# A change to a kernel

A Trainium2 kernel in Tile. Each change is traced through the code before it is run; then its result is given, and at the end why.

## The inputs

From the reference program:

~~~python
D_MODEL = 1024
BATCH = 1
SEQ = 1024
DEPTH = 1
CHUNK = 64
LEFT_CHUNKS = 8
BAND = (LEFT_CHUNKS + 1) * CHUNK
ATT_HEADS = 8
ATT_HEAD_DIM = 64
ATT_WIDTH = ATT_HEADS * ATT_HEAD_DIM
MAX_REL_DIST = 128
SGU_CHUNK = 128
SGU_GROUPS = 4
SGU_WIDTH = 512
SGU_GROUP_DIM = SGU_WIDTH // SGU_GROUPS
N_BRANCHES = 2
IN_WIDTH = 3 * ATT_WIDTH + 2 * SGU_WIDTH + N_BRANCHES * D_MODEL
D_FF = -(-(8 * D_MODEL) // (3 * 256)) * 256
EPS = 1e-6
_first_inputs = first_inputs
_narrow_inputs = first_inputs
D_PLE = 256
M_HEADS = 4
M_HEAD_DIM = 128
M_WIDTH = M_HEADS * M_HEAD_DIM
M_CONV = 5
M_CHUNK = 64
N_GATE = 4 * M_HEADS
A_HEADS = 8
A_KV_HEADS = 2
A_HEAD_DIM = 64
A_WIDTH = A_HEADS * A_HEAD_DIM
A_KV_WIDTH = A_KV_HEADS * A_HEAD_DIM
A_GROUP = A_HEADS // A_KV_HEADS
WINDOW = 128
A_BLOCK = 128
MIX_WIDTH = M_WIDTH + A_WIDTH
IN_WIDTH_2 = 4 * M_WIDTH + N_GATE + A_WIDTH + 2 * A_KV_WIDTH
D_FF_2 = ((-(-8 * D_MODEL // 3) + 255) // 256) * 256
ALPHA = (2 * DEPTH) ** 0.25
KW = 16
def setup_inputs(seed=0):
    out = dict(first_inputs(seed))
    for name, value in second_inputs(seed + 1).items():
        if name != "x":
            out[name + "_2"] = value
    for name, value in third_inputs(seed + 2).items():
        if name != "x":
            out[name + "_3"] = value
    return out
def setup_inputs(seed=0):
    import zlib
    import numpy as np
    out = dict(_drawn_inputs(seed))
    spreads = {}
    factors = {'conv_b_2': 35.832}
    for name, (base, spread) in spreads.items():
        noise = np.random.default_rng([zlib.crc32(name.encode()), seed]).standard_normal(out[name].shape)
        drawn = base * np.exp(spread * noise) if base else spread * noise
        out[name] = __import__('jax').numpy.asarray(drawn.astype(out[name].dtype))
    for name, factor in factors.items():
        out[name] = (out[name] * factor).astype(out[name].dtype)
    return out
~~~

## The kernel

This version passes the check below. Parts that the changes do not touch are left out, as marked.

~~~python
import math
from contextlib import ExitStack
import numpy as np
import concourse.bass as bass
import concourse.tile as tile
from concourse import mybir
from concourse._compat import with_exitstack
F32 = mybir.dt.float32
F32R = mybir.dt.float32r
AF = mybir.ActivationFunctionType
ALU = mybir.AluOpType
AX = mybir.AxisListType
PSUM = bass.MemoryType.PSUM
DRAM = bass.MemoryType.DRAM
P = 128
S = 1024
D = 1024
NT = S // P
KD = D // P
HS = S // 2
F_TILES = 2816 // P
LAST = 4
BIG = 1e30
EPS = 1e-6
@with_exitstack
def kernel_body(ctx: ExitStack, tc: tile.TileContext, a, out, blocks=(1, 2, 3)):
    nc = tc.nc
    mm = nc.tensor.matmul
    act = nc.scalar.activation
    stt = nc.vector.scalar_tensor_tensor
    tt = nc.vector.tensor_tensor
    ts = nc.vector.tensor_scalar
    def pool(name, bufs=1, space=None, side=None, c=ctx):
        kw = {} if space is None else {"space": space}
        if side:
            kw["side"] = side
        if space is not DRAM:
            kw["reuse_waits"] = "tile"
        return c.enter_context(tc.tile_pool(name=name, bufs=bufs, **kw))
    def f(ap):
        return ap.bitcast(F32)
    def row_bcast(src, n, off=0):
        return bass.AP(tensor=src.tensor, offset=src.offset + off, ap=[[0, P], [1, n]])
# ... lines 44 to 47 left out
    sq_c = const.tile([P, 4, P], F32, name="sq_c")
    nc.scalar.dma_start(sq_c, a["squares"])
    ident = sq_c[:, 0]
    mhalf = const.tile([P, 1], F32, name="mhalf")
    nc.vector.memset(mhalf, -0.5)
    eps_c = const.tile([P, 1], F32, name="eps_c")
    nc.vector.memset(eps_c, EPS)
    cols = const.tile([P, a["cols"].shape[1]], F32, name="cols")
    nc.scalar.dma_start(cols, a["cols"])
    COL = a["col_at"]
    half = const.tile([P, COL["halved"]], F32, name="half")
    nc.vector.tensor_scalar(out=half, in0=cols[:, 0:COL["halved"]], scalar1=0.5, scalar2=None, op0=ALU.mult)
    def col(name, i, src=None):
        o = COL[name] + i
        return (cols if src is None else src)[:, o:o + 1]
    def weight(src, pl=wp, bufs=4):
        raw = wp.tile([P, 1024], F32, name="w_raw", tag="w_raw", bufs=2)
        nc.sync.dma_start(raw, src)
        hi = pl.tile([P, 1024], F32R, name="w_hi", tag="w_hi", bufs=bufs)
        lo = pl.tile([P, 1024], F32R, name="w_lo", tag="w_lo", bufs=bufs)
        nc.vector.tensor_copy(hi, raw)
        nc.gpsimd.tensor_tensor(out=lo, in0=raw, in1=f(hi), op=ALU.subtract)
        return hi, lo
    def mm3(out_, terms, start=True, stop=True):
        n = len(terms)
        for i, ((lh, ll), (rh, rl)) in enumerate(terms):
            mm(out_, lh, rh, start=start and i == 0, stop=False)
            mm(out_, lh, rl, start=False, stop=False)
            mm(out_, ll, rh, start=False, stop=stop and i == n - 1)
    lane, turn = ["any"], [0]
    def mmtile(tag=None, bufs=2, shape=(P, 512)):
        if tag is None:
            tag = lane[0]
            if tag == "any":
                turn[0] += 1
                tag = ("mm", "mf", "mm")[turn[0] % 3]
            bufs = {"mm": 2, "mf": 1, "co": 3}[tag]
            if tag == "co":
                return pl_s[0].tile(list(shape), F32, name=tag, tag=tag, bufs=bufs)
        return ps.tile(list(shape), F32, name=tag, tag=tag, bufs=bufs)
    class on:
        def __init__(self, name):
            self.name = name
        def __enter__(self):
            self.old, lane[0] = lane[0], self.name
        def __exit__(self, *_):
            lane[0] = self.old
    def kslice(w, k, n=P):
        return tuple(t[:, k * n:(k + 1) * n] for t in w)
    def xslice(x, k, c0, c1):
        return tuple(t[:, k, c0:c1] for t in x)
    def fm(w, xh, nk=KD, k0=0, pt=None, start=True, stop=True):
        pt = mmtile() if pt is None else pt
        mm3(pt, [(kslice(w, k0 + k), xslice(xh, k, 0, HS)) for k in range(nk)], start, stop)
        return pt
    def split(hi, lo, src, scale=1.0, bias=None, eng=nc.vector):
        if bias is None:
            act(out=hi, in_=src, func=AF.Copy, scale=scale)
            if scale == 1.0:
                eng.tensor_tensor(out=lo, in0=src, in1=f(hi), op=ALU.subtract)
            else:
                stt(out=lo, in0=src, scalar=scale, in1=f(hi), op0=ALU.mult, op1=ALU.subtract)
        else:
            act(out=hi, in_=src, func=AF.Identity, bias=bias)
            stt(out=lo, in0=src, scalar=bias, in1=f(hi), op0=ALU.add, op1=ALU.subtract)
    def rstd_of(pl, ssum, n, eps, tag="rstd"):
        r = pl.tile([P, 1], F32, name=tag, tag=tag, bufs=4)
        ts(out=r, in0=ssum, scalar1=1.0 / n, scalar2=eps, op0=ALU.mult, op1=ALU.add)
        nc.gpsimd.tensor_tensor(out=r, in0=r, in1=mhalf, op=ALU.pow)
        return r
    def to_fm(xn, x_fm, t, nk=KD):
        hi, lo = x_fm[t // 4]
        c0 = (t % 4) * P
        for g in range(0, nk, 4):
            pt = mmtile("tr", 2)
            for j in range(4):
                nc.tensor.transpose(pt[:, j * P:(j + 1) * P], xn[:, (g + j) * P:(g + j + 1) * P], ident)
            pv = pt.rearrange("p (a b) -> p a b", a=4)
            split(hi[:, g:g + 4, c0:c0 + P], lo[:, g:g + 4, c0:c0 + P], pv)
    def rms_rows(pl, xt, gain, dst, tag="junk"):
        junk = pl.tile([P, D], F32, name="junk", tag=tag, bufs=1)
        ssum = pl.tile([P, 1], F32, name="ssum", tag="ssum", bufs=4)
        act(out=junk, in_=xt, func=AF.Square, accum_out=ssum)
        r = rstd_of(pl, ssum, D, EPS)
        stt(out=dst, in0=xt, scalar=r, in1=gain, op0=ALU.mult, op1=ALU.mult)
    class Staged:
        def __init__(self, *stages):
            self.stages, self.at, self.items = stages, 0, []
        def __call__(self, *item):
            if item:
                self.items.append(item)
            for k in range(len(self.stages) - 1, -1, -1):
                if 0 <= self.at - k < len(self.items):
                    self.stages[k](*self.items[self.at - k])
            self.at += 1
        def flush(self):
            for _ in self.stages[1:]:
                self()
    class FM:
        def __init__(self, parts):
            self.at = [(p_, j) for p_ in parts for j in range(p_.shape[1])]
        def __getitem__(self, idx):
            p_, k, c = idx
            if isinstance(k, slice):
                part, j = self.at[k.start]
                return part[p_, j:j + k.stop - k.start, c]
            part, j = self.at[k]
            return part[p_, j, c]
    def four(t):
        return t.rearrange("p (k c) -> p k c", c=HS)
    def fm_half(unit, tag):
        return tuple(FM([four(unit(f"{tag}{j}{g}")) for g in range(2)]) for j in range(2))
    def units(pl, n, tag="unit"):
        def unit(name):
            return pl.tile([P, 2048], F32R, name=name, tag=tag, bufs=n)
        return unit
    def same(dst, src, hf):
        return dst[:, hf * HS:(hf + 1) * HS], src
    def to_grid(dst, src, hf):
        d = dst.rearrange("p (c r) -> p c r", r=16)[:, :, 8 * hf:8 * hf + 8]
        return d, src.rearrange("p (r c) -> p c r", r=8)
    def same_rev(dst, src, hf):
        return dst[:, (1 - hf) * HS:(2 - hf) * HS], src[:, ::-1]
    def to_grid_rev(dst, src, hf):
        d, s = to_grid(dst, src, 1 - hf)
        return d, s[:, ::-1, ::-1]
    def heads_q(dst, src, hf, bias=None, view=same, eng=nc.vector):
        for h in range(2):
            o = 64 * h
            hi, sv = view(dst[o:o + 64, h], src[o:o + 64], hf)
            lo, _ = view(dst[64 - o:128 - o, h], src[o:o + 64], hf)
            split(hi, lo, sv, bias=None if bias is None else bias[o:o + 64], eng=eng)
    def heads_k(dst, dlo, src, hf, bias=None, view=same, dup=False):
        for h in range(2):
            o = 64 * h
            b = None if bias is None else bias[o:o + 64]
            hi, sv = view(dst[o:o + 64, h], src[o:o + 64], hf)
            if b is None:
                act(out=hi, in_=sv, func=AF.Copy)
            else:
                act(out=hi, in_=sv, func=AF.Identity, bias=b)
            other = view(dst[64 - o:128 - o, h], src[o:o + 64], hf)[0]
            if dup:
                nc.scalar.copy(other, hi)
            else:
                nc.gpsimd.tensor_copy(other, hi)
            for q in range(2) if dup else (h,):
                d, _ = view(dlo[64 * q:64 * q + 64, h] if dup else dlo[o:o + 64], src[o:o + 64], hf)
                if b is None:
                    tt(out=d, in0=sv, in1=f(hi), op=ALU.subtract)
                else:
                    stt(out=d, in0=sv, scalar=b, in1=f(hi), op0=ALU.add, op1=ALU.subtract)
    def heads_v(dst, vt, nb=NT):
        for g in range(0, nb, 4):
            pt = mmtile("tr", 2)
            for j in range(4):
                nc.tensor.transpose(pt[:, j * P:(j + 1) * P], vt[:, (g + j) * P:(g + j + 1) * P], ident)
            pv = pt.rearrange("p (b h d) -> p h b d", b=4, h=2)
            split(dst[:, :, g:g + 4, 0:64], dst[:, :, g:g + 4, 64:128], pv)
    def attend(*args, **kw):
        for _ in attend_steps(*args, **kw):
            pass
    def attend_steps(pl, qs, qh, ks, kl, vs, bias_of, blocks_of, dst_of, smax=640, sink=None,
               act_norm=False, deep=False, rev=False):
        extra = 1 if sink is not None else 0
        for u in range(NT // 2):
# ... lines 214 to 216 left out
            if not act_norm:
                pth, ptl = (pl.tile([P, nb, 2 * P], F32R, name=n, tag=n, bufs=1) for n in ("pth", "ptl"))
            else:
                pth, ptl = (wp.tile([P, nb, 2 * P], F32R, name=n, tag=n, bufs=4) for n in ("w_hi", "w_lo"))
            for z in range(2):
# ... lines 222 to 226 left out
                sp = pl_s[0].tile([P, np_, 512], F32, name="sp", tag="sp", bufs=(3 if deep else 2) if smax < 512 else 1)
# ... lines 228 to 234 left out
                st = pl.tile([P, smax + extra], F32, name="st", tag="st", bufs=3 if act_norm else 2)
                nmax = pl.tile([P, 1], F32, name="nmax", tag="nmax", bufs=4)
# ... lines 237 to 243 left out
                ssum = pl.tile([P, 1], F32, name="ssum", tag="ssum", bufs=4)
# ... lines 245 to 259 left out
            pv = mmtile("mm", 2)[:, :2 * P] if deep else pl_s[0].tile([P, 2 * P], F32, name="pv", tag="pv", bufs=1)
# ... lines 261 to 269 left out
            part = pl.tile([64, 2 * P], F32, name="part", tag="part", bufs=1)
# ... lines 271 to 278 left out
    def ffn(pl, x_fm, acc, w_in, w_out, before_last, done, group=2):
        pend = None
        def up(fi):
            at = tuple(pl.tile([P, S], F32R, name=f"act_{j}", tag=f"act_{j}", bufs=4) for j in ("hi", "lo"))
            wg, wu = weight(w_in[fi]), weight(w_in[F_TILES + fi])
            for hf in range(2):
                g = fm(wg, x_fm[hf])
                u = fm(wu, x_fm[hf])
                sg = pl.tile([P, HS], F32, name="sg", tag="sg", bufs=1)
# ... lines 288 to 293 left out
        def down(fis, ats, done=None):
            ws = [weight(w_out[fi]) for fi in fis]
            for t in range(NT):
                for n in range(2):
                    pt = mmtile()
                    mm3(pt, [(tuple(x[:, t * P:(t + 1) * P] for x in at), kslice(w, n, 512))
                             for at, w in zip(ats, ws)])
                    h = acc[t][:, n * 512:(n + 1) * 512]
                    tt(out=h, in0=h, in1=pt, op=ALU.add)
                if done:
                    done(t)
# ... lines 305 to 316 left out
    def tm(x_fm, t, ws, c0=0, n=512, nk=2, width=512, pt=None, start=True, stop=True, k0=0):
        pt = mmtile() if pt is None else pt
        hi, lo = x_fm[t // 4]
        r = slice((t % 4) * P, (t % 4 + 1) * P)
        terms = []
        for j, w in enumerate(ws):
            for k in range(nk):
                kk = k0 + j * nk + k
                terms.append(((hi[:, kk, r], lo[:, kk, r]),
                              tuple(x[:, k * width + c0:k * width + c0 + n] for x in w)))
        mm3(pt[:, :n], terms, start, stop)
        return pt
    def block1(x_src, begin, finish):
# ... lines 330 to 332 left out
        def new_fm(tag):
            return [fm_half(unit, f"{tag}{hf}") for hf in range(2)]
# ... lines 335 to 337 left out
        attT = rp.tile([P, 4, S], F32, name="attT")
        with ExitStack() as c:
            np1 = pool("norm1", c=c)
            gain = np1.tile([P, D], F32, name="gain")
            for t in range(NT):
                xt = np1.tile([P, D], F32, name="xt", tag="xt", bufs=4)
# ... lines 344 to 346 left out
                xn = np1.tile([P, D], F32, name="xn", tag="xn", bufs=2)
                rms_rows(np1, xt, gain, xn)
                to_fm(xn, x_fm, t)
        gates_d = dram.tile([16, P, S], F32, name="gates_d")
        with ExitStack() as c:
# ... lines 352 to 354 left out
            for hp in range(4):
# ... lines 356 to 359 left out
                kl = ap_.tile([P, S], F32R, name="kl", tag="kl", bufs=2)
                vt = ap_.tile([P, S], F32, name="vt", tag="vt", bufs=1)
# ... lines 362 to 368 left out
                for h in range(2):
                    hd = 2 * hp + h
                    bias = ap_.tile([P, 640], F32, name="bias", tag="bias", bufs=2)
# ... lines 372 to 375 left out
                    nc.vector.memset(bias[0:64, 0:64], -BIG)
                    def dst_of(u, src, hp=hp, h=h):
                        return attT[64 * h:64 * h + 64, hp, u * 256:(u + 1) * 256], src
                    attend(ap_, qs[:, h], qs[64 * h:64 * h + 64, h], ks[:, h], kl[64 * h:64 * h + 64],
                           vs[:, h], lambda t: bias[:, (4 - min(t, 4)) * P:],
                           lambda t: (max(0, t - 4), t + 1), dst_of, rev=True)
                for ci in ((0, 1, 2), (3, 4, 5, 6), (7, 8, 9, 10), (11, 12, 13, 14, 15))[hp]:
                    wg = weight(a["w_in"][16 + ci])
                    for hf in range(2):
                        with on("mf"):
                            pt = fm(wg, x_fm[hf])
                        go = ap_.tile([P, HS], F32, name="go", tag="go", bufs=2)
# ... lines 388 to 391 left out
        with ExitStack() as c:
            sp_ = pool("sgu", c=c)
            bs_b = sp_.tile([P, 512], F32, name="bs_b")
            nc.scalar.dma_start(bs_b, row_bcast(a["sgu_b"], 512))
            lg = sp_.tile([P, 512], F32, name="lg")
            nc.scalar.dma_start(lg, row_bcast(a["sgu_norm_gain"], 512))
            lb = sp_.tile([P, 512], F32, name="lb")
            nc.scalar.dma_start(lb, row_bcast(a["sgu_norm_bias"], 512))
            wsT = sp_.tile([P, 4, P], F32, name="wsT")
# ... lines 401 to 404 left out
            vln = sp_.tile([P, NT, 512], F32, name="vln")
            uT = sp_.tile([P, 4, S], F32, name="uT")
# ... lines 407 to 416 left out
            for g in range(4):
                for hf in range(2):
# ... lines 419 to 422 left out
                    mx = sp_.tile([P, 4, P], F32, name="mx", tag="mx", bufs=2)
# ... lines 424 to 429 left out
        with ExitStack() as c:
            bp = pool("br", c=c)
            att_u = [tuple(bp.tile([P, 4, HS], F32R, name=f"att{hf}{j}") for j in range(2)) for hf in range(2)]
# ... lines 433 to 437 left out
            for ci in range(8):
                w = weight(a["w_br"][ci])
                for hf in range(2):
                    gs = []
                    for b in range(2):
                        g = bp.tile([P, HS], F32, name="gt", tag="gt", bufs=4)
# ... lines 444 to 454 left out
        h = [hp_.tile([P, D], F32, name=f"h{t}") for t in range(NT)]
        h_fm = new_fm("h1")
        with ExitStack() as c:
            np1 = pool("norm2", c=c)
            gain = np1.tile([P, D], F32, name="gain")
# ... lines 460 to 463 left out
            def norm(t):
                xns[t] = np1.tile([P, D], F32, name="xn", tag="xn", bufs=2)
                rms_rows(np1, h[t], gain, xns[t])
# ... lines 467 to 477 left out
        def before_last():
            mo.close()
            nxt.append(begin())
            np1 = pool("norm3", c=mp)
            gain = np1.tile([P, D], F32, name="gain")
            nc.scalar.dma_start(gain, row_bcast(a["norm_final"], D))
            nxt.append((np1, gain))
# ... lines 485 to 491 left out
    def layer_norm(pl, src, dst, n, eps, g, b):
        nch = (n + 511) // 512
        st = pl.tile([P, nch, 6], F32, name="bn_st", tag="bn_st", bufs=3)
        for i in range(nch):
            nc.vector.bn_stats(out=st[:, i], in_=src[:, i * 512:(i + 1) * 512])
        mv = pl.tile([P, 2], F32, name="bn_mv", tag="bn_mv", bufs=4)
        nc.vector.bn_aggr(out=mv, in_=st)
        r = rstd_of(pl, mv[:, 1:2], 1, eps, "lrstd")
        ts(out=dst, in0=src, scalar1=mv[:, 0:1], scalar2=r, op0=ALU.subtract, op1=ALU.mult)
        if g is not None:
            tt(out=dst, in0=dst, in1=g, op=ALU.mult)
            (nc.gpsimd if n == D else nc.vector).tensor_tensor(out=dst, in0=dst, in1=b, op=ALU.add)
    ALPHA = 2.0 ** 0.25
    x2_d = dram.tile([S, D], F32, name="x2_d")
    def begin2():
        st = ExitStack()
        unit = units(pool("m2", c=st), 8)
        return st, [fm_half(unit, f"x2{hf}") for hf in range(2)]
    def finish1(t, ht, nxt, pl):
        nc.sync.dma_start(x2_d[t * P:(t + 1) * P], ht)
        to_fm(ht, nxt[1], t)
    mix_d = dram.tile([4, P, S], F32, name="mix_d")
    pj_d = [dram.tile([P, S], F32, name=f"pj_d{j}") for j in range(6)]
    pp_d = dram.tile([2, NT, P, HS], F32, name="pp_d")
    rows_d = dram.tile([2, 8, S], F32, name="rows_d")
    dec_d = dram.tile([8, 8], F32, name="dec_d")
    late = []
    def flush():
        while late:
            nc.sync.dma_start(*late.pop(0))
    def gqa(unit, unitb, h):
        with ExitStack() as c:
            gp = pool("gqa", c=c)
            pl_s[0] = pool("s2", space=PSUM, c=c)
            far = gp.tile([P, 384], F32, name="far")
            nc.scalar.dma_start(far, a["far"])
            sink = gp.tile([P, 8], F32, name="sink")
            nc.scalar.dma_start(sink, row_bcast(a["attn_sink_2"], 8))
            ts(out=sink, in0=sink, scalar1=-1.0, scalar2=None, op0=ALU.mult)
            def staged(src):
                r = wp.tile([P, S], F32, name="w_raw", tag="w_raw", bufs=2)
                nc.sync.dma_start(r, src)
                return r
            def halves(x):
                return [x[:, hf * HS:(hf + 1) * HS] for hf in range(2)]
# ... lines 537 to 542 left out
            def load_q(hp):
                qs = two(gp.tile([P, 2048], F32R, name="qs", tag="qs", bufs=1) if hp % 2 else unitb("qs"))
                for hf, v in enumerate(halves(staged(pj_d[2 + hp]))):
                    heads_q(qs, v, hf, eng=nc.gpsimd if hp else nc.vector)
                return qs
# ... lines 548 to 553 left out
            for hp in range(4):
                aT = gp.tile([P, S], F32, name="aT", tag="aT", bufs=2)
                for hh in range(2):
                    hd = 2 * hp + hh
                    kv = hd // 4
                    bias = gp.tile([P, 384], F32, name="bias", tag="bias", bufs=2)
                    nc.gpsimd.tensor_scalar(out=bias, in0=far, scalar1=-(2.0 ** (2 - hd)), scalar2=None, op0=ALU.mult)
                    def bias_of(t):
                        return bias[:, (P if t == 0 else 0):(256 if t == NT - 1 else 384)]
                    def dst_of(u, src, aT=aT, hh=hh):
                        return aT[64 * hh:64 * hh + 64, u * 256:(u + 1) * 256], src
                    attend(gp, qs[:, hh], qs[64 * hh:64 * hh + 64, hh], ks[:, kv], kl[64 * hh:64 * hh + 64, kv],
# ... lines 566 to 582 left out
    def ple_proj(pl):
        p = [weight(a["p_2"][k]) for k in range(2)]
        for n in range(2):
            w = weight(a["w_ple_proj_2"][n, 0])
            for t in range(NT):
                pt = mmtile()
                mm3(pt, [(kslice(x, t), kslice(w, k, 512)) for k, x in enumerate(p)])
                o = pl.tile([P, HS], F32, name="pj", tag="pj", bufs=2)
                act(out=o, in_=pt, func=AF.Copy)
                nc.scalar.dma_start(pp_d[n, t], o)
    def mlstm(x_fm):
        rs = ExitStack()
        lc = pool("mcols", side="right", c=rs)
        acols = lc.tile([P, NT, 2, 4], F32, name="acols")
        wacols = lc.tile([P, NT, 2, 4], F32, name="wacols")
        emcols = lc.tile([P, NT, 2, 4], F32, name="emcols")
        dec = lc.tile([P, 2, 4, NT], F32, name="dec")
        KS = 128.0 ** -0.5
        with ExitStack() as c:
            rp = pool("rows", c=c)
            def row(name):
                return rp.tile([64, S], F32, name=name)
# ... lines 605 to 620 left out
            def scan(o, d0, d1, op0, op1):
                sc = nc.vector.tensor_tensor_scan
                sc(out=o[0:4], data0=d0[0:4], data1=d1[0:4], initial=0.0, op0=op0, op1=op1)
                r = slice(None, None, -1)
                sc(out=o[32:36, r], data0=d0[32:36, r], data1=d1[32:36, r], initial=0.0, op0=op0, op1=op1)
# ... lines 626 to 631 left out
            mp_ = rp.tile([64, NT], F32, name="mp_")
            ml = rp.tile([64, NT], F32, name="ml")
# ... lines 634 to 638 left out
            nc.vector.tensor_copy(ml[32:64], M3[32:64, :, 0])
            def to_cols(dst, src):
                pt = mmtile("tr", 2)
                for ci in range(NT):
                    nc.tensor.transpose(pt[:, ci * 64:(ci + 1) * 64], src[:, ci * P:(ci + 1) * P], ident[0:64, 0:64])
                nc.vector.tensor_copy(dst, pt.rearrange("p (c d r) -> p c d r", c=NT, d=2)[:, :, :, 0:4])
            def bc(x):
                return x.unsqueeze(2).to_broadcast([64, NT, P])
# ... lines 647 to 668 left out
        for tag, n, bufs in (("xp", S + 4, 2), ("qk", S, 3), ("th", S, 1), ("kw0", S, 1), ("kw1", S, 1)):
            lp.tile([P, n], F32, name=tag, tag=tag, bufs=bufs)
        vt = lp.tile([P, NT, 4, V1], F32, name="vt")
# ... lines 672 to 677 left out
        for h in range(4):
            qk = []
            for j in (h, 4 + h):
                w = weight(a["w_in_2"][j])
                xp = lp.tile([P, S + 4], F32, name="xp", tag="xp", bufs=2)
# ... lines 683 to 686 left out
                y = lp.tile([P, S], F32, name="qk", tag="qk", bufs=3)
                th = lp.tile([P, S], F32, name="th", tag="th", bufs=1)
# ... lines 689 to 698 left out
            st = [lp.tile([P, NT, V1], F32, name=f"st{d}", tag=f"st{d}") for d in range(2)]
            W = [lp.tile([P, S], F32, name=f"W{d}", tag=f"W{d}") for d in range(2)]
            qw = [lp.tile([P, S], F32, name=f"qw{d}", tag=f"qw{d}") for d in range(2)]
            kw = [lp.tile([P, S], F32, name=f"kw{d}", tag=f"kw{d}") for d in range(2)]
            hm = lp.tile([P, NT, P], F32, name="hm", tag="hm", bufs=1)
# ... lines 704 to 743 left out
            for d in range(2):
                zero = 0 if d == 0 else NT - 1
                for c0 in range(0, NT, 3):
# ... lines 747 to 754 left out
                    dn = lp.tile([P, 3], F32, name="dn", tag="dn", bufs=4)
# ... lines 756 to 761 left out
                    else:
                        h2 = lp.tile([P, 3, P], F32, name="h2", tag="h2", bufs=1)
# ... lines 764 to 766 left out
            so = lp.tile([P, S], F32, name="so", tag="so", bufs=2)
# ... lines 768 to 772 left out
            mv = lp.tile([P, NT, 2], F32, name="mv", tag="mv")
            rs_ = lp.tile([P, NT], F32, name="rs_", tag="rs_")
            for ci in range(NT):
                bs = lp.tile([P, 6], F32, name="bs", tag="bs", bufs=2)
# ... lines 777 to 783 left out
            hT = lp.tile([P, S], F32, name="hT", tag="hT", bufs=2)
# ... lines 785 to 792 left out
            for j in ((0, 1), (2,), (3,), (4, 5))[h]:
                w = weight(a["w_in_2"][(12, 13, 8, 9, 10, 11)[j]])
                for hf in range(2):
                    pj = lp.tile([P, HS], F32, name="pj", tag="pj", bufs=2)
# ... lines 797 to 803 left out
    def load_fm(r, src, nk, eng=nc.vector):
        for k in range(nk):
            for hf in range(2):
                hi, lo = (x[:, k, 0:HS] for x in r[hf])
                nc.sync.dma_start(f(lo), src[k][:, hf * HS:(hf + 1) * HS])
                act(out=hi, in_=f(lo), func=AF.Copy)
                eng.tensor_tensor(out=lo, in0=f(lo), in1=f(hi), op=ALU.subtract)
    def block2(x2, begin, finish):
# ... lines 812 to 819 left out
        h = [hp_.tile([P, D], F32, name=f"h{t}") for t in range(NT)]
        mix = gqa(unit, unitb, h)
        x_fm = [fm_half(u, "y2") for u in (unitb, unit)]
        with ExitStack() as c:
            np_ = pool("ln1", c=c)
            g, b = (np_.tile([P, D], F32, name=n) for n in ("lng", "lnb"))
# ... lines 826 to 828 left out
            def rows(t):
                for n, ws in enumerate(wss):
                    pt = tm(mix, t, ws)
                    hh = h[t][:, n * 512:(n + 1) * 512]
                    tt(out=hh, in0=hh, in1=pt, op=ALU.add)
            def cols_of(t):
                to_fm(h[t], x_fm, t)
                act(out=h[t], in_=h[t], func=AF.Copy, scale=ALPHA)
# ... lines 837 to 841 left out
        def before_last():
            mo.close()
            nxt.append(begin())
            np_ = pool("ln2", c=hs)
            g, b = (np_.tile([P, D], F32, name=n) for n in ("lng", "lnb"))
            nc.scalar.dma_start(g, row_bcast(a["ln2_g_2"], D))
            nc.scalar.dma_start(b, row_bcast(a["ln2_b_2"], D))
            nxt.append((np_, g, b))
        with ExitStack() as c:
            pp = pool("ple", c=c)
            for n in range(2):
                ws = [weight(a["w_ple_gate_2"][n, j]) for j in range(4)]
                for t in range(NT):
                    pb = pp.tile([P, HS], F32, name="pb", tag="pb", bufs=4)
                    nc.sync.dma_start(pb, pp_d[n, t])
                    pa = tm(x_fm, t, ws)
                    sg = pp.tile([P, HS], F32, name="sg", tag="sg", bufs=2)
                    act(out=sg, in_=pa, func=AF.Sigmoid)
                    tt(out=sg, in0=sg, in1=pb, op=ALU.mult)
                    hh = h[t][:, n * 512:(n + 1) * 512]
                    nc.gpsimd.tensor_tensor(out=hh, in0=hh, in1=sg, op=ALU.add)
        done = Staged(lambda t: layer_norm(nxt[1][0], h[t], h[t], D, 1e-5, *nxt[1][1:]),
                      *(lambda t, fn=fn: fn(t, h[t], nxt[0], nxt[1][0]) for fn in finish))
# ... lines 865 to 869 left out
    x3_d = dram.tile([S, D], F32, name="x3_d")
    y_d = dram.tile([KD, P, S], F32, name="y_d")
    z_d = dram.tile([KD, P, S], F32, name="z_d")
    cv_d = dram.tile([4, P, S], F32, name="cv_d")
    rpb_d = dram.tile([8, 16, 31 * 16], F32, name="rpb_d")
    g3, xn3 = [None], {}
    def begin3():
        st = ExitStack()
        unit = units(pool("m4", c=st), 8)
        return st, [fm_half(unit, f"x3{hf}") for hf in range(2)]
    def finish2(t, ht, nxt, pl):
        if t == 0:
            g3[0] = pl.tile([P, D], F32, name="g3")
            nc.scalar.dma_start(g3[0], row_bcast(a["ln_g_3"], D))
        nc.sync.dma_start(x3_d[t * P:(t + 1) * P], ht)
        xn3[t] = pl.tile([P, D], F32, name="xn", tag="xn", bufs=3)
        rms_rows(pl, ht, g3[0], xn3[t])
    def finish2_fm(t, ht, nxt, pl):
        to_fm(xn3.pop(t), nxt[1], t)
    def group_norm_gate(pl, items, tag="sq"):
        rs, zs = [], []
        for v, hf, k, gain, dst in items:
            sq = pl.tile([P, HS], F32, name="sq", tag=tag, bufs=1)
            act(out=sq, in_=v, func=AF.Square)
            pt = mmtile()
            mm(pt, sq_c[:, 1], sq, start=True, stop=True)
            z = pl.tile([P, HS], F32, name="z", tag="z", bufs=2)
            nc.scalar.dma_start(z, z_d[k, :, hf * HS:(hf + 1) * HS])
            r = pl.tile([P, HS], F32, name="gr", tag="gr", bufs=2)
            nc.vector.tensor_copy(r, pt)
            rs.append(r)
            zs.append(z)
        for r in rs:
            act(out=r, in_=r, func=AF.Ln, scale=1.0 / 64, bias=eps_c)
        for r in rs:
            act(out=r, in_=r, func=AF.Exp, scale=-0.5)
        for z in zs:
            th = pl.tile([P, HS], F32, name="sq", tag=tag, bufs=1)
            act(out=th, in_=z, func=AF.Tanh, scale=0.5)
            stt(out=z, in0=th, scalar=1.0, in1=z, op0=ALU.add, op1=ALU.mult)
        for (v, hf, k, gain, dst), r, z in zip(items, rs, zs):
            stt(out=r, in0=v, scalar=gain, in1=r, op0=ALU.mult, op1=ALU.mult)
            if dst is None:
                nc.gpsimd.tensor_tensor(out=r, in0=r, in1=z, op=ALU.mult)
                nc.sync.dma_start(y_d[k, :, hf * HS:(hf + 1) * HS], r)
            else:
                tt(out=r, in0=r, in1=z, op=ALU.mult)
                split(dst[0], dst[1], r)
    def block3(x3, begin, finish):
        x_st, x_fm = x3
        w3 = a["w_in_3"]
        TAP, PAD = 31, 15
        POOL_TAPS = 10
# ... lines 923 to 926 left out
        nas, us = ExitStack(), ExitStack()
        np_ = pool("na", side="right", c=nas)
        pl_s[0] = pool("s3", space=PSUM, c=nas)
        mask = np_.tile([P, 768], F32, name="mask")
        nc.scalar.dma_start(mask, a["na_mask"])
        cp = pool("conv", side="right", c=us)
        def glu(i):
            wb, wa = weight(w3[4 + i]), weight(w3[i])
            u = cp.tile([P, S + 2 * PAD], F32, name="u", tag="u", bufs=2)
            nc.gpsimd.memset(u[:, 0:PAD], 0.0)
            nc.gpsimd.memset(u[:, S + PAD:], 0.0)
            for hf in range(2):
                sg = cp.tile([P, HS], F32, name="sg", tag="sg", bufs=1)
                act(out=sg, in_=fm(wb, x_fm[hf]), func=AF.Tanh, scale=0.5, bias=col("b_in_3", 4 + i, half))
                ts(out=sg, in0=sg, scalar1=1.0, scalar2=0.5, op0=ALU.add, op1=ALU.mult)
                stt(out=u[:, PAD + hf * HS:PAD + (hf + 1) * HS], in0=fm(wa, x_fm[hf]), scalar=col("b_in_3", i), in1=sg,
                    op0=ALU.add, op1=ALU.mult)
                yield 1
            return u
        def dwconv(i, u):
            y = cp.tile([P, S], F32, name="cy", tag="cy", bufs=2)
            y2 = cp.tile([P, S], F32, name="y2", tag="y2")
            for k in range(TAP):
# ... lines 950 to 957 left out
                else:
                    pr = cp.tile([P, S], F32, name="pr", tag="pr", bufs=1)
                    act(out=pr, in_=src, func=AF.Copy, scale=w)
                    nc.gpsimd.tensor_tensor(out=y2, in0=y2, in1=pr, op=ALU.add)
            tt(out=y, in0=y, in1=y2, op=ALU.add)
            nc.sync.dma_start(cv_d[i], y)
        def conv_ln(cp2, n_fm, hf):
            n_fm.extend(cp2.tile([P, 4, HS], F32R, name=f"cn{j}", tag=f"cn{j}") for j in range(2))
            for t in range(4):
                cv = cp2.tile([P, 4, P], F32, name="cv", tag="cv", bufs=2)
                c0 = (4 * hf + t) * P
                nc.scalar.dma_start(cv, cv_d[:, :, c0:c0 + P].rearrange("i p c -> p i c"))
                pt = mmtile()
                for i in range(4):
                    nc.tensor.transpose(pt[:, i * P:(i + 1) * P], cv[:, i], ident)
                xn = cp2.tile([P, 512], F32, name="xn", tag="xn", bufs=2)
                layer_norm(cp2, pt, xn, 512, EPS, None, None)
                pt = mmtile()
                for i in range(4):
                    nc.tensor.transpose(pt[:, i * P:(i + 1) * P], xn[:, i * P:(i + 1) * P], ident)
                sl = cp2.tile([P, 4, P], F32, name="sl", tag="sl", bufs=1)
                for i in range(4):
                    act(out=sl[:, i], in_=pt[:, i * P:(i + 1) * P], func=AF.Identity, scale=col("cln_g_3", i),
                        bias=col("cln_b_3", i))
                sl = sl.rearrange("p i c -> p (i c)")
                act(out=xn, in_=sl, func=AF.Tanh, scale=0.5)
                stt(out=sl, in0=xn, scalar=1.0, in1=sl, op0=ALU.add, op1=ALU.mult)
                hi, lo = (x[:, :, t * P:(t + 1) * P] for x in n_fm)
                split(hi, lo, sl.rearrange("p (i c) -> p i c", i=4), scale=0.5)
                yield 1
        def conv_pw(cp2, n_fm, hf):
            for i in range(0, 4, 2):
                wpw = weight(a["pw_w"][i // 2])
                items = []
                for j in range(2):
                    pv = fm(wpw, n_fm, nk=4, k0=4 * j)
                    v = cp2.tile([P, HS], F32, name="v", tag=("cv", "xn")[i // 2], bufs=2)
                    act(out=v, in_=pv, func=AF.Identity, bias=col("pw_b_3", i + j))
                    items.append((v, hf, i + j, col("gn_conv_g_3", i + j, half), None))
                    yield 1
                group_norm_gate(cp2, items, "sl")
        def zgate(pl, i):
            j = 8 + i if i < 4 else 20 + i
            wz = weight(w3[j])
            for hf in range(2):
                zr = pl.tile([P, HS], F32, name="zr", tag="zr", bufs=2)
                act(out=zr, in_=fm(wz, x_fm[hf]), func=AF.Identity, bias=col("b_in_3", j))
                nc.sync.dma_start(z_d[i, :, hf * HS:(hf + 1) * HS], zr)
                yield 1
        pend = []
        def na_pair(hp):
            wq, wk, wv = (weight(w3[j * 4 + hp]) for j in (3, 4, 5))
            qs = np_.tile([P, 2, S], F32R, name="qs", tag="qs", bufs=1)
            ks = np_.tile([P, 2, S], F32R, name="ks", tag="ks", bufs=1)
            kl = np_.tile([P, S], F32R, name="kl", tag="kl", bufs=1)
            vs = np_.tile([P, 2, NT, P], F32R, name="vs", tag="vs", bufs=1)
            vt = np_.tile([P, S], F32, name="vt", tag="vt", bufs=1)
            for hf in range(2):
                heads_q(qs, fm(wq, x_fm[hf]), hf, col("b_in_3", 12 + hp), to_grid_rev)
            for hf in range(2):
                heads_k(ks, kl, fm(wk, x_fm[hf]), hf, col("b_in_3", 16 + hp), to_grid)
            if pend:
                na_gate(*pend.pop(), None)
            for hf in range(2):
                d, sv = to_grid(vt, fm(wv, x_fm[hf]), hf)
                act(out=d, in_=sv, func=AF.Identity, bias=col("b_in_3", 20 + hp))
            heads_v(vs, vt)
            yield "in"
            aT = np_.tile([P, S], F32, name="aT", tag="vt", bufs=1)
            for h in range(2):
                hd = 2 * hp + h
                hk = np_.tile([P, 384], F32, name="hk", tag="hk", bufs=1)
                nc.scalar.dma_start(hk, bass.AP(tensor=rpb_d.tensor, offset=rpb_d.offset + hd * 16 * 496,
                                                ap=[[16, 8], [496, 16], [1, 384]]))
                bias = np_.tile([P, 768], F32, name="bias", tag="bias", bufs=1)
                for j in range(2):
                    sl = slice(384 * j, 384 * (j + 1))
                    stt(out=bias[:, sl], in0=hk, scalar=8.0, in1=mask[:, sl], op0=ALU.mult, op1=ALU.add)
                def bias_of(t):
                    o = 0 if t in (0, NT - 1) else 384
                    return bias[:, o + (P if t == 0 else 0):o + (256 if t == NT - 1 else 384)]
                def dst_of(u, src, aT=aT, h=h):
                    o = aT[64 * h:64 * h + 64].rearrange("p (r c) -> p c r", c=64)[:, 16 * u:16 * u + 16]
                    return o, src.rearrange("p (c r) -> p c r", r=16)
                yield from attend_steps(np_, qs[:, h], qs[64 * h:64 * h + 64, h], ks[:, h], kl[64 * h:64 * h + 64], vs[:, h],
                                        bias_of, lambda t: (max(0, t - 1), min(NT, t + 2)), dst_of, smax=384, rev=True)
            pend.append((hp, aT))
        def na_gate(hp, aT, last):
            group_norm_gate(np_, [(aT[:, hf * HS:(hf + 1) * HS], hf, 4 + hp, col("gn_att_g_3", hp, half),
                                   [x[:, 0] for x in last[hf]] if last else None) for hf in range(2)])
        def weave(main, *streams):
            left = [[st[0], [g for g, _ in st[1]], 0, sum(c for _, c in st[1]) / st[2]] for st in streams]
            def steps(st, upto):
                while st[1] and (upto is None or st[2] < upto):
                    with on(st[0]):
                        if next(st[1][0], None) is None:
                            st[1].pop(0)
                        else:
                            st[2] += 1
            for i, _ in enumerate(main):
                for st in left:
                    steps(st, st[3] * (i + 1))
            for st in left:
                steps(st, None)
        def conv_in(i):
            u = yield from glu(i)
            dwconv(i, u)
        lane[0] = "mm"
        for i in range(2):
            weave((), ("mf", [(conv_in(i), 2)], 1))
        p0 = na_pair(0)
        next(p0)
        weave(p0, ("mf", [(conv_in(2), 2), (conv_in(3), 2), (zgate(np_, 4), 2), (zgate(np_, 0), 2)], 8))
        us.close()
        with ExitStack() as c:
            cp2 = pool("conv2", side="right", c=c)
            n_fm = [[], []]
            p1 = na_pair(1)
            next(p1)
            weave(p1, ("mm", [(zgate(np_, i), 2) for i in (5, 1, 2, 3)] + [(conv_pw(cp2, n_fm[0], 0), 4)], 8),
                  ("mf", [(conv_ln(cp2, n_fm[0], 0), 4)], 5))
            p2 = na_pair(2)
            next(p2)
            weave(p2, ("mm", [(zgate(np_, i), 2) for i in (6, 7)] + [(conv_pw(cp2, n_fm[1], 1), 4)], 8),
                  ("mf", [(conv_ln(cp2, n_fm[1], 1), 4)], 4))
# ... lines 1083 to 1085 left out
        with ExitStack() as c:
            yp = pool("y3", c=c)
            unit = units(yp, 4)
            sev = [yp.tile([P, 3, HS], F32R, name="y3", tag="y3", bufs=4) for _ in range(4)]
            last = [[yp.tile([P, 1, HS], F32R, name="y7", tag="y7", bufs=4) for j in range(2)] for hf in range(2)]
            y_fm = [tuple(FM([four(unit("y3a")), sev[2 * hf + j], last[hf][j]]) for j in range(2)) for hf in range(2)]
            load_fm(y_fm, y_d, KD - 1)
            h = [yp.tile([P, D], F32, name=f"h{t}") for t in range(NT)]
            for t in range(NT):
                nc.scalar.dma_start(h[t], x3_d[t * P:(t + 1) * P])
            def w_out(t, n, ws, **kw):
                hh = h[t][:, n * 512:(n + 1) * 512]
                tt(out=hh, in0=hh, in1=tm(y_fm, t, ws, **kw), op=ALU.add)
            def known():
                for n in range(2):
                    ws = [weight(a["w_out_3"][n, j]) for j in range(3)]
                    for t in range(NT):
                        w_out(t, n, ws)
                        yield 1
            weave(p3, ("any", [(known(), 16)], 8))
            lane[0] = "any"
            na_gate(*pend.pop(), last)
            g = np_.tile([P, D], F32, name="fg", tag="qs", bufs=1)
            nc.scalar.dma_start(g, row_bcast(a["final_g_3"], D))
            ws = [weight(a["w_out_3"][n, 3]) for n in range(2)]
            for t in range(NT):
                for n in range(2):
                    w_out(t, n, ws[n:n + 1], k0=6)
                rms_rows(np_, h[t], g, h[t], "ks")
                finish[0](t, h[t])
        nas.close()
    def to_out(t, ht, *_):
        nc.sync.dma_start(out[t * P:(t + 1) * P], ht)
    def start(nxt, finish):
        with tc.tile_pool(name="xin", bufs=2) as pl:
            for t in range(NT):
                xt = pl.tile([P, D], F32, name="xt")
                nc.sync.dma_start(xt, a["x"][t * P:(t + 1) * P])
                for fn in finish:
                    fn(t, xt, nxt, pl)
        return nxt
# ... lines 1127 to 1136 left out
def _fm(w):
    k, n = w.shape
    return w.reshape(k // P, P, n // P, P).transpose(2, 1, 0, 3).reshape(n // P, P, k)
def _tm(w):
    k, n = w.shape
    return w.reshape(k // 256, 2, P, n // 512, 512).transpose(3, 0, 2, 1, 4).reshape(n // 512, k // 256, P, 1024)
def _colv(v):
    return v.reshape(-1, P).T
# ... lines 1145 to 1198 left out
    rs = np.clip(rr - 4, 0, 8)
# ... lines 1200 to 1212 left out
_NAMES = ["squares", "cols", "x", "norm_mix", "w_in", "w_vs", "rel", "sgu_norm_gain", "sgu_norm_bias", "sgu_wT", "sgu_b",
# ... lines 1214 to 1217 left out
def kernel(**inputs):
# ... lines 1219 to 1221 left out
    data, at = _layout(inputs)
    nc = _bacc.Bacc("TRN2", target_bir_lowering=False, num_devices=1)
    arrays, args = {}, {"col_at": at}
    for name in _NAMES:
        v = data[name]
        arrays[f"in_{name}_dram"] = v
        args[name] = nc.dram_tensor(f"in_{name}_dram", v.shape, mybir.dt.from_np(v.dtype), kind="ExternalInput").ap()
    out = nc.dram_tensor("out_0_dram", (S, D), F32, kind="ExternalOutput").ap()
# ... lines 1230 to 1234 left out
~~~

## The check

Each version is built for the chip and then run in the instruction-level simulator with its race detector on. The run must end, and the outputs must be finite and agree with the reference within bounds. A version can fail by a data race, a semaphore race, a deadlock, NaN or inf, wrong values, a read of memory that it has not written, or a refusal by the build. The simulator fills memory that was never written with NaN and refuses most reads of bytes that still belong to an earlier tile. Tile gives a tile its slot at its first write; tiles of one tag take their slots in the order in which the code first writes them, while other ready work may be reordered; a deadlock over slots is found when the kernel is built. The race detector takes semaphore waits and drains, with what follows from them, as order. Queue order serves between TensorE's matmuls and transposes, except in the row-tile case below; on another engine it does not order a compute instruction's write after an earlier compute instruction's read, whatever the distance. It also counts as data races, when nothing orders them, two engines on one PSUM bank and 32-partition quadrant, reads included; two matmuls from different row tiles of one tiling mode into one bank and quadrant; and two Pool instructions in which different Q7 cores both read or both write the same 16 partitions, the cores being counted from each operand's start partition. A wait on an engine's compute instruction covers its earlier compute instructions. Most reads of SBUF or PSUM bytes last written under another tensor's name are refused, padding included.

## Change 1, to the kernel above

~~~diff
--- before.py
+++ after.py
@@ -886,35 +886,30 @@
         rms_rows(pl, ht, g3[0], xn3[t])
     def finish2_fm(t, ht, nxt, pl):
         to_fm(xn3.pop(t), nxt[1], t)
-    def group_norm_gate(pl, items, tag="sq"):
-        rs, zs = [], []
-        for v, hf, k, gain, dst in items:
+    def group_norm_gate(pl, vs, gains, zd, yd, tag="sq"):
+        z = pl.tile([P, 2, HS], F32, name="z", tag="z", bufs=1)
+        nc.scalar.dma_start(z, zd)
+        r = pl.tile([P, 2, HS], F32, name="gr", tag="gr", bufs=1)
+        for i, v in enumerate(vs):
             sq = pl.tile([P, HS], F32, name="sq", tag=tag, bufs=1)
             act(out=sq, in_=v, func=AF.Square)
             pt = mmtile()
             mm(pt, sq_c[:, 1], sq, start=True, stop=True)
-            z = pl.tile([P, HS], F32, name="z", tag="z", bufs=2)
-            nc.scalar.dma_start(z, z_d[k, :, hf * HS:(hf + 1) * HS])
-            r = pl.tile([P, HS], F32, name="gr", tag="gr", bufs=2)
-            nc.vector.tensor_copy(r, pt)
-            rs.append(r)
-            zs.append(z)
-        for r in rs:
-            act(out=r, in_=r, func=AF.Ln, scale=1.0 / 64, bias=eps_c)
-        for r in rs:
-            act(out=r, in_=r, func=AF.Exp, scale=-0.5)
-        for z in zs:
+            nc.vector.tensor_copy(r[:, i], pt)
+        yield 1
+        act(out=r, in_=r, func=AF.Ln, scale=1.0 / 64, bias=eps_c)
+        act(out=r, in_=r, func=AF.Exp, scale=-0.5)
+        for i, v in enumerate(vs):
             th = pl.tile([P, HS], F32, name="sq", tag=tag, bufs=1)
-            act(out=th, in_=z, func=AF.Tanh, scale=0.5)
-            stt(out=z, in0=th, scalar=1.0, in1=z, op0=ALU.add, op1=ALU.mult)
-        for (v, hf, k, gain, dst), r, z in zip(items, rs, zs):
-            stt(out=r, in0=v, scalar=gain, in1=r, op0=ALU.mult, op1=ALU.mult)
-            if dst is None:
-                nc.gpsimd.tensor_tensor(out=r, in0=r, in1=z, op=ALU.mult)
-                nc.sync.dma_start(y_d[k, :, hf * HS:(hf + 1) * HS], r)
-            else:
-                tt(out=r, in0=r, in1=z, op=ALU.mult)
-                split(dst[0], dst[1], r)
+            act(out=th, in_=z[:, i], func=AF.Tanh, scale=0.5)
+            stt(out=z[:, i], in0=th, scalar=1.0, in1=z[:, i], op0=ALU.add, op1=ALU.mult)
+            stt(out=r[:, i], in0=v, scalar=gains[i], in1=r[:, i], op0=ALU.mult, op1=ALU.mult)
+        if yd is None:
+            tt(out=r, in0=r, in1=z, op=ALU.mult)
+        else:
+            nc.gpsimd.tensor_tensor(out=r, in0=r, in1=z, op=ALU.mult)
+            nc.sync.dma_start(yd, r)
+        return r
     def block3(x3, begin, finish):
         x_st, x_fm = x3
         w3 = a["w_in_3"]
@@ -986,16 +981,23 @@
                 split(hi, lo, sl.rearrange("p (i c) -> p i c", i=4), scale=0.5)
                 yield 1
         def conv_pw(cp2, n_fm, hf):
+            late = None
+            c = slice(hf * HS, (hf + 1) * HS)
             for i in range(0, 4, 2):
                 wpw = weight(a["pw_w"][i // 2])
-                items = []
+                vs = []
                 for j in range(2):
                     pv = fm(wpw, n_fm, nk=4, k0=4 * j)
                     v = cp2.tile([P, HS], F32, name="v", tag=("cv", "xn")[i // 2], bufs=2)
                     act(out=v, in_=pv, func=AF.Identity, bias=col("pw_b_3", i + j))
-                    items.append((v, hf, i + j, col("gn_conv_g_3", i + j, half), None))
+                    vs.append(v)
                     yield 1
-                group_norm_gate(cp2, items, "sl")
+                if late:
+                    yield from late
+                late = group_norm_gate(cp2, vs, [col("gn_conv_g_3", i + j, half) for j in range(2)],
+                                       z_d[i:i + 2, :, c].rearrange("k p c -> p k c"),
+                                       y_d[i:i + 2, :, c].rearrange("k p c -> p k c"), "sl")
+            yield from late
         def zgate(pl, i):
             j = 8 + i if i < 4 else 20 + i
             wz = weight(w3[j])
@@ -1017,7 +1019,8 @@
             for hf in range(2):
                 heads_k(ks, kl, fm(wk, x_fm[hf]), hf, col("b_in_3", 16 + hp), to_grid)
             if pend:
-                na_gate(*pend.pop(), None)
+                for _ in na_gate(*pend.pop()):
+                    pass
             for hf in range(2):
                 d, sv = to_grid(vt, fm(wv, x_fm[hf]), hf)
                 act(out=d, in_=sv, func=AF.Identity, bias=col("b_in_3", 20 + hp))
@@ -1042,9 +1045,14 @@
                 yield from attend_steps(np_, qs[:, h], qs[64 * h:64 * h + 64, h], ks[:, h], kl[64 * h:64 * h + 64], vs[:, h],
                                         bias_of, lambda t: (max(0, t - 1), min(NT, t + 2)), dst_of, smax=384, rev=True)
             pend.append((hp, aT))
-        def na_gate(hp, aT, last):
-            group_norm_gate(np_, [(aT[:, hf * HS:(hf + 1) * HS], hf, 4 + hp, col("gn_att_g_3", hp, half),
-                                   [x[:, 0] for x in last[hf]] if last else None) for hf in range(2)])
+        def na_gate(hp, aT, last=None):
+            r = yield from group_norm_gate(
+                np_, [aT[:, hf * HS:(hf + 1) * HS] for hf in range(2)], [col("gn_att_g_3", hp, half)] * 2,
+                z_d[4 + hp].rearrange("p (k c) -> p k c", k=2),
+                None if last else y_d[4 + hp].rearrange("p (k c) -> p k c", k=2))
+            if last:
+                for hf in range(2):
+                    split(last[hf][0][:, 0], last[hf][1][:, 0], r[:, hf])
         def weave(main, *streams):
             left = [[st[0], [g for g, _ in st[1]], 0, sum(c for _, c in st[1]) / st[2]] for st in streams]
             def steps(st, upto):
@@ -1074,12 +1082,12 @@
             n_fm = [[], []]
             p1 = na_pair(1)
             next(p1)
-            weave(p1, ("mm", [(zgate(np_, i), 2) for i in (5, 1, 2, 3)] + [(conv_pw(cp2, n_fm[0], 0), 4)], 8),
-                  ("mf", [(conv_ln(cp2, n_fm[0], 0), 4)], 5))
+            weave(p1, ("mf", [(conv_ln(cp2, n_fm[0], 0), 4)], 4),
+                  ("mm", [(zgate(np_, i), 2) for i in (5, 1, 2, 3)] + [(conv_pw(cp2, n_fm[0], 0), 6)], 8))
             p2 = na_pair(2)
             next(p2)
-            weave(p2, ("mm", [(zgate(np_, i), 2) for i in (6, 7)] + [(conv_pw(cp2, n_fm[1], 1), 4)], 8),
-                  ("mf", [(conv_ln(cp2, n_fm[1], 1), 4)], 4))
+            weave(p2, ("mf", [(conv_ln(cp2, n_fm[1], 1), 4)], 4),
+                  ("mm", [(zgate(np_, i), 2) for i in (6, 7)] + [(conv_pw(cp2, n_fm[1], 1), 6)], 8))
             p3 = na_pair(3)
             next(p3)
         x_st.close()
@@ -1104,7 +1112,8 @@
                         yield 1
             weave(p3, ("any", [(known(), 16)], 8))
             lane[0] = "any"
-            na_gate(*pend.pop(), last)
+            for _ in na_gate(*pend.pop(), last):
+                pass
             g = np_.tile([P, D], F32, name="fg", tag="qs", bufs=1)
             nc.scalar.dma_start(g, row_bcast(a["final_g_3"], D))
             ws = [weight(a["w_out_3"][n, 3]) for n in range(2)]
~~~

### Trace

1. Hunks in order.
 - `group_norm_gate` becomes a generator. It takes `vs, gains, zd, yd`; `z` and `gr` become `[P, 2, HS]` with bufs=1; one DMA loads `z`; there is one `yield 1`; Ln, Exp and the final product run on the whole pair; one DMA stores it; `r` is returned.
 - `conv_pw` keeps a pending gate in `late` and drains it one iteration later. It yields more often and passes permuted slices of `z_d` and `y_d`.
 - `na_pair` exhausts `na_gate` in a loop.
 - `na_gate` becomes a generator. It passes `z_d[4 + hp]` split into two halves and does the `last` split itself.
 - The two weaves list `mf` (`conv_ln`) first and count 6 for `conv_pw`.
 - The final `na_gate` is exhausted in a loop.

2. Space. Old `z` and `gr` were 512 floats with two slots, 4 KiB per tag. New ones are 1024 floats with one slot, also 4 KiB. Tag `sl` stays 2 KiB. No growth.

3. Does every generator body actually run? Calling `group_norm_gate(...)` in `conv_pw` executes nothing.
 - Trip i=0: `fm` for j=0 and j=1, two yields, `late` is None, then gate A is created from already evaluated arguments.
 - Trip i=2: two more `fm`, two yields, then `yield from late` runs gate A with its one yield. Gate B is then created.
 - After the loop, `yield from late` runs gate B.
 
 That makes 2+2+1+1 = 6 yields, matching the count 6. Every yield is 1, never None, so `steps` does not pop early. `na_gate` is driven by `for _ in ...: pass` at both callers, and `r = yield from` receives the returned tile. Local names `c` and `late` shadow outer ones only inside `conv_pw`, which uses neither outer one.

4. Is `n_fm` complete before `conv_pw` reads it?
 - First weave: `mf` advances 4/4 = 1 per main step, `mm` advances (8+6)/8 = 1.75. After main step 4, `conv_ln` has made its fourth yield, with all four column blocks split. `mm` has made 7 of its 8 zgate yields. At step 5 the bound is 8.75, so the ninth resume starts `conv_pw`.
 - Second weave: `mm` advances (4+6)/8 = 1.25. At step 3 the bound is 3.75, so 4 yields, all zgate. At step 4 `mf` goes first and finishes block t=3; then `mm` with bound 5 pops the zgate and starts `conv_pw`.
 
 That second case is tight. It holds because `mf` is now listed first. The yield count of `attend_steps` is left out, but both rates are per main step, and with a short main the closing loop runs `mf` to its end first. So the order does not depend on it.

5. Do `v` tiles live longer than their slots? Gate A is delayed past the two `v` tiles of i=2. The tag is `("cv", "xn")[i // 2]`, bufs=2: A's two values hold both `cv` slots, B's both `xn` slots. Between creation and gate A no new `cv` tile is written, because this half's `conv_ln` has ended by step 4. The other half's `conv_ln` starts in the next weave, after `steps(st, None)` has drained `conv_pw`. Within a tag, each later first write follows, in code order, the last use of the tile whose slot it takes, so no slot cycle arises.

6. Single slots of `z`, `gr`, `sl`. In gate A, `sq` for i=0 is written by ScalarE and read by the matmul; i=1 then reuses the slot. Each `th` is read by its `stt` before the next. During the `yield 1`, `z` and `gr` are held, but only attention and the suspended `mm` stream itself are around. Attention uses `np_`, while these tiles are in `cp2`. Gate B's `z` load comes after A's Pool product and B's `gr` after A's store in code order. The wait for a held slot therefore points backwards only. In `np_`, each `na_gate` is exhausted at once.

7. PSUM. Each `pt = mmtile()` is written by one start/stop matmul and copied by `nc.vector.tensor_copy(r[:, i], pt)` before the yield. No bank is held across the yield. The copy stays within one 512-float bank, and Tile orders the TensorE write and VectorE read.

8. Is `z_d` written before each load? Block 0 is written in the p0 weave; 1, 2 and 3 in p1 ahead of `conv_pw` in the same `mm` list. So `z_d[0:2]` and `z_d[2:4]` are whole for both halves. `na_gate` 0 uses block 4 (p0 weave), 1 uses 5 (p1 weave), 2 uses 6 and 3 uses 7 (p2 weave). Each is earlier in code. `rearrange("k p c -> p k c")` only permutes on the DRAM side; the SBUF side keeps partitions in dim 0, which is what the Trainium skill's DMA rules ask. The last dim is contiguous, 512 floats.

9. Are the stores placed right? `r[:, j]` goes to `y_d[i + j, :, c]`, the old `k = i + j`. For attention, `k=2` splits S=1024 into halves of 512, so index hf equals the old slice. `load_fm(y_fm, y_d, KD - 1)` reads blocks 0 to 6. Conv gates write 0–3 for both halves, `na_gate` 0–2 write 4–6, the last inside `next(p3)`. All precede the load in code, and these are Tile DRAM tiles with tracked accesses.

10. Operands. `act(out=r, in_=r, ...)` covers `[P, 2, HS]`, with both halves written by the copies. `z` is filled wholly by its DMA. The Pool product reads SBUF only and has equal shapes. `gains[i]` is a `[P, 1]` column from `half`. Products are unchanged: v·gain·rstd·z(1+tanh). The two-input VectorE ops all start at partition 0.

11. `aT` and `vt` share tag `vt`, one slot. In `na_pair`, the loop exhausts the gate, including both `stt` reads of `aT`, before `to_grid(vt, ...)` leads to the first write of `vt`. Closed by `for _ in na_gate(*pend.pop()): pass`.

12. Last gate: `yd` is None, so VectorE makes `r`, and `split(last[hf][0][:, 0], last[hf][1][:, 0], r[:, hf])` gets `[P, HS]` views on all sides. `r` is not reused afterwards. Tag `qs` for `fg` is unaffected.

13. Weighing: no fault was found. The riskiest access is the second weave's `conv_pw` reading `n_fm[1]` at main step 4, closed by `conv_ln` being listed first at 4/4. Next is the delayed gate A over two `cv` slots, closed by the separate `xn` tag. The forecast is a pass.

Verdict before the run: it passes the check (chance of passing: 90 in 100).

### Result

The version passed the check.

## Why change 1 passed

A near version read memory that it had not written, or went out of bounds:

~~~text
RuntimeError: Attempt to read data for sbuf tensor cn0_23306 (id: 2468) accessed memory that's potentially conflicting with
  - cn0_22213 (line 960, id: 2303)
~~~

From that version to this one:

~~~diff
--- before.py
+++ after.py
@@ -1083,10 +1083,10 @@
             p1 = na_pair(1)
             next(p1)
-            weave(p1, ("mm", [(zgate(np_, i), 2) for i in (5, 1, 2, 3)] + [(conv_pw(cp2, n_fm[0], 0), 6)], 8),
-                  ("mf", [(conv_ln(cp2, n_fm[0], 0), 4)], 5))
+            weave(p1, ("mf", [(conv_ln(cp2, n_fm[0], 0), 4)], 4),
+                  ("mm", [(zgate(np_, i), 2) for i in (5, 1, 2, 3)] + [(conv_pw(cp2, n_fm[0], 0), 6)], 8))
             p2 = na_pair(2)
             next(p2)
-            weave(p2, ("mm", [(zgate(np_, i), 2) for i in (6, 7)] + [(conv_pw(cp2, n_fm[1], 1), 6)], 8),
-                  ("mf", [(conv_ln(cp2, n_fm[1], 1), 4)], 4))
+            weave(p2, ("mf", [(conv_ln(cp2, n_fm[1], 1), 4)], 4),
+                  ("mm", [(zgate(np_, i), 2) for i in (6, 7)] + [(conv_pw(cp2, n_fm[1], 1), 6)], 8))
             p3 = na_pair(3)
             next(p3)
~~~

`weave` fixes the order of the code: per main step it resumes each stream in list order until its count reaches `st[3] * (i + 1)`. `conv_pw` must not call `fm(wpw, n_fm, nk=4, k0=4 * j)` before `conv_ln` has split all four column blocks into `cn0` and `cn1`.

In the second weave the `mm` list counts 2 + 2 + 6 = 10 over 8, or 1.25 per step. At step 3 its bound 3.75 stops it after four `zgate` yields; at step 4 the bound is 5, so it starts `conv_pw`. `conv_ln` runs at 4/4 and finishes its fourth block in that same step. Listing `("mf", [(conv_ln(cp2, n_fm[1], 1), 4)], 4)` first keeps the write ahead of the read.

The near version had the same rates there but `mm` first, so `fm` came with three blocks written. Its message fits: a read of `cn0_23306` found bytes of `cn0_22213`, likely the first half's `cn0` in the same slot. Its first weave was not at fault: `conv_ln` at 4/5 ended at step 4 (bound 3.2), and `conv_pw` began at step 5 (bound 8.75).

Before the change, `conv_pw` counted 4: rate 8/8, start at step 5. The rule, that most reads of bytes still belonging to an earlier tile are refused, comes from the check, and the message shows such a refusal.

On a chip. No chip run of this version is shown, and a pass in the simulator leaves that open.

The trace in hindsight. The forecast was right. Step 4 decided it: it found the start of `conv_pw` and the end of `conv_ln` in the same fourth step of the second weave, closed by `mf` standing first. One detail in step 4 is false: "the ninth resume starts `conv_pw`". The four `zgate` generators take three resumes each, two yields and one exhaustion, so `conv_pw` starts on the thirteenth resume and gives the ninth counted yield; the conclusion stands. The length of `attend_steps` is left out, but the trace argued that a short main changes nothing, since the closing loop also drains `mf` first. The pass settles the delayed gate over the `cv` and `xn` slots in the simulator.

To carry over. When a change to yield counts shifts the rates of interleaved generators, recompute for each main step the counts of producer and consumer, and where both meet in one step check which stream is listed first.
